# A change to a kernel

A Trainium2 kernel in Tile. Each change is traced through the code before it is run; then its result is given, and at the end why.

## The inputs

From the reference program:

~~~python
D_MODEL = 1024
BATCH = 1
SEQ = 256
DEPTH = 4
HEAD_DIM = 64
ROT_DIM = HEAD_DIM // 4
ROPE_THETA = 500000.0
N_MIXERS = 3
A_HEADS = D_MODEL // HEAD_DIM
A_KV_HEADS = 4
A_WINDOW = 128
WIN_BLK = 128
B_HEADS = D_MODEL // HEAD_DIM
B_GROUPS = ((128, 1), (512, 4), (2048, 16))
C_HEADS = D_MODEL // HEAD_DIM
MOBA_BLOCK = 256
MOBA_TOPK = 3
MOBA_QCHUNK = 16
D_FF = ((8 * D_MODEL + 3 * 256 - 1) // (3 * 256)) * 256
DN_ALPHA = (2 * DEPTH) ** 0.25
DN_BETA = (8 * DEPTH) ** -0.25
LN_EPS = 1e-5
NEG = -1e30
DEPTH_2 = 2
MEM_TOKENS = 256
N_BRANCH = 4
BRANCH_DIM = 512
CONV_DIM = 512
CONV_WIDTH = 3
DSA_HEADS = 8
DSA_HEAD_DIM = 64
IDX_HEADS = 8
IDX_DIM = 64
TOPK_MAX = 256
Q_BLOCK = 128
HG_HEADS = 4
HG_DK = 128
HG_DV = 128
HG_CHUNK = 64
MEM_HEADS = 4
MEM_HEAD_DIM = 128
ROT_DIM_2 = DSA_HEAD_DIM // 4
FFN_DIM = ((8 * D_MODEL // 3 + 255) // 256) * 256
EPS = 1e-6
IN_COLS = sum(SPLIT_SIZES)
_drawn_inputs = setup_inputs
def setup_inputs(seed=0):
    out = dict(first_inputs(seed))
    for name, value in second_inputs(seed + 1).items():
        if name != "x":
            out[name + "_2"] = value
    return out
def setup_inputs(seed=0):
    import zlib
    import numpy as np
    out = dict(_drawn_inputs(seed))
    spreads = {}
    factors = {'a_b_qkv': 2.876,
     'a_sinks': 5.562,
     'dsa_q_norm_2': 8.0,
     'dsa_k_norm_2': 8.0,
     'hgrn_lower_bounds_2': 4.111,
     'hgrn_out_norm_2': 5.581,
     'mem_norm_2': 8.0,
     'mem_q_norm_2': 8.0,
     'mem_k_norm_2': 8.0,
     'norm_ffn_2': 2.752}
    for name, (base, spread) in spreads.items():
        noise = np.random.default_rng([zlib.crc32(name.encode()), seed]).standard_normal(out[name].shape)
        drawn = base * np.exp(spread * noise) if base else spread * noise
        out[name] = __import__('jax').numpy.asarray(drawn.astype(out[name].dtype))
    for name, factor in factors.items():
        out[name] = (out[name] * factor).astype(out[name].dtype)
    return out
~~~

## The kernel

This version passes the check below. Parts that the changes do not touch are left out, as marked.

~~~python
import heapq
from contextlib import ExitStack
import numpy as np
import concourse.bass as bass
import concourse.tile as tile
from concourse import bacc, bass_utils, mybir
F32 = mybir.dt.float32
F32R = mybir.dt.float32r
I32 = mybir.dt.int32
AF = mybir.ActivationFunctionType
ALU = mybir.AluOpType
AX = mybir.AxisListType
P = 128
S = 256
D = 1024
NT = S // P
# ... lines 17 to 23 left out
EPS = 1e-6
NEG = -1e30
RAW = 4
# ... lines 27 to 34 stand in the diff
ORD = ("idx", "iq", "dq", "mq", "cx", "cc", "cb")
BC = 2
# ... lines 37 to 43 stand in the diff
PTN = 2
MM = 3
XT = 8
# ... lines 47 to 50 left out
class Event:
    def __init__(self, flow):
        self.flow, self.time, self.waiters = flow, None, []
    def set(self, time=None):
        self.time = self.flow.cur if time is None else time
        for g in self.waiters:
            self.flow.at(self.time, g)
        self.waiters = []
class Buf:
    def __init__(self, slots, t):
        self.slots, self.t, self.also = slots, t, None
    def __getitem__(self, k):
        return self.t[k]
    def free(self, time=None):
        f = self.slots.flow
        f.at(f.cur if time is None else time, lambda: self.slots.release(self.t))
        if self.also:
            self.also.free(time)
class Slots:
    def __init__(self, flow, n, make, back=None):
        self.flow, self.n, self.make, self.back, self.waiters = flow, n, make, back, []
    def want(self, *args):
        return (self, args)
    def two(self, *args):
        return (self, (2, args))
    def take(self, args):
        if args and args[0] == 2:
            return [self.take(args[1]) for _ in range(2)] if self.n > 1 else None
# ... lines 79 to 81 left out
    def release(self, t):
# ... lines 83 to 85 left out
        while self.waiters:
            got = self.take(self.waiters[0][1])
            if got is None:
                break
            self.flow.resume(self.waiters.pop(0)[0], got)
class Flow:
    LAT = 250.0
    def __init__(self):
        self.now = self.cur = 0.0
        self.heap, self.asks, self.seq = [], [], 0
        self.busy = dict(act=0.0, dve=0.0, pool=0.0, dma=0.0)
        self.table = None
        self.idle = {"act": [], "dve": []}
# ... lines 99 to 104 stand in the diff
    def spawn(self, gen):
        self.at(self.cur, gen)
    def resume(self, gen, value=None):
        try:
            while True:
                got = gen.send(value)
                value = None
                if isinstance(got, float):
                    if got <= self.cur:
                        continue
                    self.at(got, gen)
                elif isinstance(got, Event):
                    if got.time is None:
                        got.waiters.append(gen)
                    elif got.time <= self.cur:
                        continue
                    else:
                        self.at(got.time, gen)
                elif got[0] in self.idle:
                    self.seq += 1
                    self.idle[got[0]].append((got[1], self.seq, self.cur, gen))
                    if len(self.idle[got[0]]) == 1:
# ... lines 127 to 133 stand in the diff
                        value = slots.take(args)
                        if value is not None:
                            continue
                    slots.waiters.append((gen, args))
# ... lines 138 to 140 left out
    def rank(self, ask):
        r = ask[0]
        if r == (5, 0) and self.lag > self.limit:
# ... lines 144 to 150 stand in the diff
        able = [a for a in asks if not hold or a[0] <= 0 or self.cur >= a[2] + PATIENCE]
        best = min(able, key=lambda a: (-1 if a[0] == 1 and self.stock < LOW else a[0], a[1]), default=None)
        if self.busy[eng] > self.cur + SLACK:
            again = self.busy[eng] - SLACK
        elif best is None:
            again = self.cur + 200.0
        else:
            asks.remove(best)
            self.resume(best[3])
            again = max(self.cur, self.busy[eng] - SLACK)
        if asks:
            self.at(again, lambda: self.grant(eng))
    def run(self):
        while self.heap or self.asks:
            while self.heap and self.heap[0][0] <= self.now:
                time, _, what = heapq.heappop(self.heap)
                self.cur = max(time, self.cur)
                if callable(what):
                    what()
# ... lines 170 to 176 stand in the diff
            elif self.heap:
                self.now = self.heap[0][0]
    def op(self, eng, ns):
        end = max(self.busy[eng], self.cur) + ns
        self.busy[eng] = end
        return end + self.LAT
    def act(self, n, table=None):
        ns = n / 1.2 + 120
        if table is not None and table != self.table:
# ... lines 186 to 192 left out
    def pe(self, ns):
        while self.spans and self.spans[0][1] < self.now - 3413:
            self.spans.pop(0)
        share = sum(b - max(a, self.now - 3413) for a, b in self.spans) / 3413
        self.cold = share < 0.97 if self.cold else share < 0.35
        if self.cold:
            ns *= 2
        if self.spans and self.spans[-1][1] == self.now:
            self.spans[-1][1] += ns
        else:
            self.spans.append([self.now, self.now + ns])
        self.now += ns
        self.cur = self.now
        return self.now + PELAT
# ... lines 207 to 209 left out
    def free(self):
        self.h.free()
        self.l.free()
# ... lines 213 to 225 left out
class Net:
    def __init__(self, nc, tc, ctx, t_in, out):
# ... lines 228 to 232 left out
        sb, ps = pool("work"), pool("psum", space=bass.MemoryType.PSUM)
        def slots(tag, n, p=sb):
            return Slots(f, n, lambda shape, dt=F32: p.tile(shape, dt, tag=tag, name=self.nm(tag), bufs=n))
        self.raw = slots("raw", RAW)
        wh, wl = slots("wh", WSP), slots("wl", WSP)
        self.wsp = Slots(f, WSP, lambda shape: (wh.make(shape, F32R), wl.make(shape, F32R)))
        self.xs = slots("x", 4)
        self.xT = slots("xT", XT)
        self.bc = slots("bc", BC)
        self.s = slots("s", SLOTS)
        self.sc = self.pieces("sc", SCN)
        self.pT = self.pieces("pT", PTN)
        self.mm = slots("mm", MM, ps)
        self.acc = slots("acc", 8 - MM, ps)
        self.sm = pool("small", 4)
        self.lead = Slots(f, MM - 1, lambda: None)
        self.turns = Slots(f, 2, lambda _: None)
        self.octets = Slots(f, OCT, lambda _: None)
        self.quads = Slots(f, QUADS, lambda _: None)
        self.plan, self.groups, self.rows = [], {}, {}
    def pieces(self, tag, n):
        buf = self.const.tile([P, n * 1560], F32, name=tag)
        def cut(w):
            left = [buf[:, k * w:(k + 1) * w] for k in range(n * 1560 // w)]
            return Slots(self.f, len(left), lambda: left.pop(0), left.append)
        return {w: cut(w) for w in (520, 1560)}
    def room(self, slots, n):
        return slots[520 if n <= 256 else 1560].want()
# ... lines 261 to 266 stand in the diff
    def small(self, shape, tag):
        return self.sm.tile(shape, F32, tag=tag, name=self.nm(tag))
    def event(self):
        return Event(self.f)
    def group(self, key, w, *ranges, rows=256):
        g = [Piece(self.f, [w[k:k + rows, a:b].rearrange("(k p) c -> p k c", p=P) for a, b in ranges])
             for k in range(0, w.shape[0], rows)]
        assert key not in self.groups
        self.groups[key] = g
        self.plan += g
    def loader(self):
        nc = self.nc
        for piece in self.plan:
            shape = [P, piece.srcs[0].shape[1], sum(s.shape[2] for s in piece.srcs)]
            raw = yield self.raw.want(shape)
            at = 0
            for src in piece.srcs:
                nc.sync.dma_start(raw[:, :, at:at + src.shape[2]], src)
                at += src.shape[2]
            self.f.spawn(self.split(piece, raw, shape, self.f.op("dma", shape[1] * shape[2] * 1.45) + 1800))
    def split(self, piece, raw, shape, arrival):
        nc, f = self.nc, self.f
        yield arrival
        piece.buf = yield self.wsp.want(shape)
        h, l = piece.buf.t
        yield "act", 1
        nc.scalar.copy(h[:], raw[:])
        end = f.act(shape[1] * shape[2])
        piece.hready.set(end)
# ... lines 296 to 298 left out
        end = f.dve(shape[1] * shape[2])
        raw.free(end)
        piece.ready.set(end)
        f.stock += 1
    def dense(self, t, xt, key, ps):
        nc, f = self.nc, self.f
        n, pieces = ps.shape[-1], self.groups[key]
        last = 2 * len(pieces) - 1
        left, todo = [3] * len(pieces), [3] * (last + 1)
        waiting, there = [], lambda ev: ev is None or ev.time is not None and ev.time <= f.cur
        count = 0
        def product(a, b, j, k):
# ... lines 311 to 317 stand in the diff
        def flush():
            for w in [w for w in waiting if there(w[0])]:
                waiting.remove(w)
                product(*w[1:])
        for j, piece in enumerate(pieces):
            yield piece.hready
            h, l = piece.buf.t
            for k in (2 * j, 2 * j + 1):
# ... lines 326 to 333 left out
                waiting += [(piece.ready, xt.h, l, j, k), (part(xt.levs), xt.l, h, j, k)]
# ... lines 335 to 339 left out
        return f.now + PELAT
# ... lines 341 to 343 left out
    def proj(self, t, xt, key, n=512):
        lead = None if t == NT - 1 else (yield self.lead.want())
        ps = yield self.mm.want([P, 512])
        ps.also = lead
        end = yield from self.dense(t, xt, key, ps[:, :n])
        return ps, end
    def turn(self, blocks, rank):
        nc = self.nc
        ps = yield self.acc.want([P, 512])
        yield "pe", rank
        for j, b in enumerate(blocks):
# ... lines 355 to 357 left out
    def turned(self, blocks, dst, rank):
        n = len(blocks)
        ps = yield from self.turn(blocks, rank)
        p3 = ps[:, :n * P].rearrange("p (j t) -> p j t", j=n)
        busy = self.f.busy
        if max(busy["act"], self.f.cur) < max(busy["dve"], self.f.cur) + AUTO:
            self.nc.scalar.copy(dst, p3)
            end = self.f.act(n * P)
        else:
            self.nc.vector.tensor_copy(dst, p3)
# ... lines 368 to 370 left out
    def parts(self, h, l, blocks, rank, hev=None, lev=None):
        n = len(blocks)
        ps = yield from self.turn(blocks, rank)
        p3 = ps[:, :n * P].rearrange("p (j t) -> p j t", j=n)
        self.nc.scalar.copy(h, p3)
        end = self.f.act(n * P)
        if hev:
            hev.set(end)
        yield end
        self.nc.vector.tensor_sub(l, p3, h)
        end = self.f.dve(n * P)
        ps.free(end)
        if lev:
            lev.set(end)
# ... lines 385 to 392 left out
    def parts_x(self, x, rank, hurried=False, late=0.0, then=None):
# ... lines 394 to 407 left out
    def add_row(self, key, row, n=D):
# ... lines 409 to 419 left out
    def setup(self):
# ... lines 421 to 424 left out
        for z, nme in enumerate(("positions", "positions_2")):
# ... lines 426 to 472 left out
        self.roped.set(f.dve(400))
# ... lines 474 to 476 left out
    def rotate(self, q, nh, tab):
# ... lines 478 to 480 left out
        a, b = a[:, :nh, :], b[:, :nh, :]
        c = tab[:, 0].rearrange("p a e -> p (a e)")[:, None, :].to_broadcast([P, nh, 16])
        eng.tensor_tensor(a, q[:, :, 0:16], c, op=ALU.mult)
        eng.tensor_tensor(b[:, :, 0:8], q[:, :, 8:16], tab[:, 1, 0][:, None, :].to_broadcast([P, nh, 8]), op=ALU.mult)
        eng.tensor_tensor(b[:, :, 8:16], q[:, :, 0:8], tab[:, 1, 1][:, None, :].to_broadcast([P, nh, 8]), op=ALU.mult)
        eng.tensor_tensor(q[:, :, 0:16], a, b, op=ALU.add)
        self.f.dve(nh * 16)
# ... lines 488 to 544 stand in the diff
        for z, s in enumerate(scs):
            if max(f.busy["act"], first) < f.busy["dve"] + SCA:
                nc.scalar.mul(s[:, :n], s[:, :n], l[:, z:z + 1])
                ends.append(f.act(n))
# ... lines 549 to 576 stand in the diff
        for c in range(2):
            self.group((i, "q", c), w, (c * 512, c * 512 + 512))
    def shared_a(self, i, j):
        sh = dict(kT=[None] * NT, v=[None] * NT, kv=[self.event() for _ in range(NT)], left=[NT])
# ... lines 581 to 583 left out
    def mixer_a(self, i, j, t, xt, sh):
        nc, f = self.nc, self.f
        ps, end = yield from self.proj(t, xt, (i, "kv"))
        f.spawn(self.kv_a(t, i, ps, end, sh))
        qT = [None] * 2
        qe = [self.event() for _ in range(2)]
        for c in range(2):
            ps, end = yield from self.proj(t, xt, (i, "q", c))
            f.spawn(self.q_a(t, i, c, ps, end, sh, qT, qe[c]))
# ... lines 593 to 598 left out
        for c in range(2):
            yield qe[c]
            f.spawn(self.octet_a(t, c, qT, sh, m, l, oT, oT.evs[c]))
        f.spawn(self.after_a(sh, oT.evs))
        return oT
    def after_a(self, sh, evs):
        for ev in evs:
            yield ev
        sh["left"][0] -= 1
        if sh["left"][0] == 0:
            for z in sh["kT"] + sh["v"]:
                z.free()
    def kv_a(self, t, i, ps, end, sh):
# ... lines 612 to 620 left out
        end = f.dve(256)
# ... lines 622 to 632 left out
        sh["kv"][t].set()
    def q_a(self, t, i, c, ps, end, sh, qT, ev):
# ... lines 635 to 639 left out
        end = f.dve(512)
# ... lines 641 to 649 left out
        ev.set()
    def octet_a(self, t, c, qT, sh, m, l, oT, done):
# ... lines 652 to 658 stand in the diff
            h = 8 * c + hh
            r = slice((hh % 2) * HD, (hh % 2) * HD + HD)
            g = h // 4
            heads.append(([qT[c][r, hh // 2, :]],
# ... lines 663 to 670 stand in the diff
    def finish_heads(self, ops, nb, oT, k0, hev, lev):
        nc, f = self.nc, self.f
        p3 = ops[:, :nb * P].rearrange("p (j t) -> p j t", j=nb)
        h, l = oT.h[:, k0:k0 + nb, :], oT.l[:, k0:k0 + nb, :]
        nc.scalar.copy(h, p3)
        end = f.act(nb * P)
        if hev:
            hev.set(end)
        yield end
        nc.vector.tensor_sub(l, p3, h)
        end = f.dve(nb * P)
        ops.free(end)
        lev.set(end)
# ... lines 684 to 691 left out
    def shared_bc(self, ng):
        e = lambda: [[self.event() for _ in range(NT)] for _ in range(4)]
        return dict(v={}, qk={}, ready=e(), count=[[0] * NT for _ in range(4)], heads=[0] * 4)
    def mixer_bc(self, i, mask_ids, t, xt, sh):
# ... lines 696 to 699 left out
        for qd in range(4):
            sh["count"][qd][t] = ng + (ng if qd % 2 == 0 else 0)
            for g in range(ng):
                if qd % 2 == 0:
                    ps, end = yield from self.proj(t, xt, (i, "v", qd, g))
                    f.spawn(self.v_bc(t, qd, g, ps, end, sh))
                ps, end = yield from self.proj(t, xt, (i, "qk", qd, g))
                f.spawn(self.qk_bc(t, qd, g, ps, end, sh, tab))
            f.spawn(self.quad(t, qd, mask_ids, sh, oT))
        xt.free()
        return oT
    def arrived(self, t, qd, sh):
        sh["count"][qd][t] -= 1
        if sh["count"][qd][t] == 0:
            sh["ready"][qd][t].set()
# ... lines 715 to 719 left out
        end = f.act(512)
# ... lines 721 to 729 left out
        end = f.act(512)
# ... lines 731 to 738 left out
    def quad(self, t, qd, mask_ids, sh, oT):
# ... lines 740 to 746 left out
            yield oT.evs[qd - 1]
        m = self.small([P, 4], "m4")
# ... lines 749 to 755 stand in the diff
        else:
            split = [range(g, min(g + 2, ng)) for g in range(0, ng, 2)]
        heads = []
        for hh in range(4):
            r = slice((hh % 2) * HD, (hh % 2) * HD + HD)
            banks = []
            for gs in split:
                a, b = mask_ids[gs[0]], mask_ids[gs[-1]] + 1
                mask = self.masks[:, a:b, P:] if t == 0 else self.masks[:, a:b, :].rearrange("p g s -> p (g s)")
                if t == 0 and ng == 1:
                    mask = self.masks[:, a, P:]
                banks.append(([(g, sh["qk"][qd, g, u][r, 2 + hh // 2, :]) for g in gs for u in ts], mask))
# ... lines 768 to 775 stand in the diff
            for g in range(ng):
                for u in range(NT):
# ... lines 778 to 783 left out
    def square(self, out, src, acc, bias=0.0):
        self.nc.scalar.activation(out, src, AF.Square, scale=1.0 / 32, bias=bias, accum_out=acc)
        return self.f.act(out.shape[-1] + 220)
    def norm(self, t, r, old, gb, st):
# ... lines 788 to 804 left out
        halves = [slice(0, 512), slice(512, 1024)]
        def center():
            for hs in halves:
# ... lines 808 to 819 left out
        for hs in halves:
# ... lines 821 to 825 left out
    def resid(self, t, r, c, x, alpha, ps, end, st):
        nc, f = self.nc, self.f
        kind, acc = st or ("", None)
# ... lines 829 to 832 left out
        nc.vector.scalar_tensor_tensor(r[:, cs], x[:, cs], alpha, ps[:], op0=ALU.mult, op1=ALU.add,
                                       accum_out=acc[:, c:c + 1] if kind == "sum" else None)
        end = f.dve(512)
        ps.free(end)
        if kind == "bn":
            if t:
                yield "dve", 0
            nc.vector.bn_stats(acc[:, c, :], r[:, cs])
            end = f.dve(512)
        elif kind == "sq":
            yield end
            end = self.square(x[:, cs], r[:, cs], acc[:, c:c + 1])
# ... lines 845 to 885 left out
    def ffn(self, t, i, xt):
        f = self.f
        hid = {}
        acc = []
        for ch in range(6):
# ... lines 891 to 893 left out
            hid[ch] = [self.event()]
            if n == 512:
                ev = [self.event()]
                f.spawn(self.silu(t, n, g, end, ev))
                u, end = yield from self.proj(t, xt, (i, "u", ch))
                f.spawn(self.hidden(t, n, u, u[:], end, ev, hid[ch]))
            else:
                xt.free()
                ev = [self.event()]
                f.spawn(self.silu(t, n, g, end, ev, True))
                f.spawn(self.hidden(t, n, g, g[:, 256:512], end, ev, hid[ch]))
            if ch > 0:
                yield from self.down(t, i, ch - 1, hid.pop(ch - 1), acc)
        return (yield from self.down(t, i, 5, hid.pop(5), acc))
    def silu(self, t, n, g, end, ev, keep=False):
# ... lines 909 to 912 left out
        end = f.act(n, "silu")
        if not keep:
            g.free(end)
        ev.append(b)
        ev[0].set(end)
    def hidden(self, t, n, u, us, end, ev, hid):
# ... lines 919 to 923 left out
        end = f.dve(n)
# ... lines 925 to 932 left out
        hid[0].set()
    def down(self, t, i, ch, hid, acc):
        nc, f = self.nc, self.f
        yield hid[0]
        if not acc:
            for c in range(2):
                acc.append((yield self.acc.want([P, 512])))
# ... lines 940 to 942 left out
        ends = []
        for c in range(2) if ch == 5 else (None,):
            for k, piece in enumerate(pieces):
                yield piece.ready
                wh, wl = piece.buf.t
                for cc in (0, 1) if c is None else (c,):
                    cs = slice(cc * 512, cc * 512 + 512)
                    a = acc[cc][:]
                    yield "pe", (5, t)
# ... lines 952 to 958 stand in the diff
        hh.free()
        hl.free()
        return acc, ends
    def add_norm(self, t, i, acc, ends, sh):
# ... lines 963 to 966 left out
        for c in range(2):
            ev = self.event()
            evs.append(ev)
            f.spawn(self.then(self.resid(t, r, c, self.x[t], ALPHA, acc[c], ends[c], st), ev))
# ... lines 971 to 977 left out
    def weights(self):
# ... lines 979 to 999 left out
        for li in range(DEPTH_2):
            key = ("h", li)
            if li:
                self.add_row((key, "mnorm"), self.i["mem_norm_2"])
            self.add_row((key, "norm"), self.i["norm_mix_2"][li])
            self.add_row((key, "norm2"), self.i["norm_ffn_2"][li])
            self.weights_hybrid(li)
    def tokens(self, t):
        nc, f = self.nc, self.f
        xt = yield from self.parts_x(self.x[t], (0, t))
        for i in range(DEPTH):
# ... lines 1011 to 1014 left out
            if kind == 0:
                f.spawn(self.prescale(t, i, xt))
# ... lines 1017 to 1025 left out
            acc, ends = yield from self.ffn(t, i, xt)
# ... lines 1027 to 1045 left out
        end = self.f.dve(1100)
# ... lines 1047 to 1054 left out
        self.seg1, self.ends = (self.masks[:, k:k + 2, :].rearrange("p a s -> p (a s)") for k in (2, 4))
# ... lines 1056 to 1087 left out
        ps = yield self.acc.want([P, 512])
# ... lines 1089 to 1109 left out
        self.at = c([P, 4, P], "at")
# ... lines 1111 to 1153 left out
        end = self.root(ss[:], 1)
# ... lines 1155 to 1203 left out
    def hybrid(self, t, li):
        nc, f = self.nc, self.f
        key = ("h", li)
# ... lines 1207 to 1263 left out
        acc, ends = yield from self.ffn(t, key, ft)
# ... lines 1265 to 1267 left out
        for c in range(2):
            ev = self.event()
            evs.append(ev)
            f.spawn(self.then(self.resid(t, r, c, self.x[t], 1.0, acc[c], ends[c], st), ev))
        for c, ev in enumerate(evs):
# ... lines 1273 to 1278 left out
    def idx(self, t, ps, end, sh):
# ... lines 1280 to 1285 left out
        kk, v, iw = keep[:, 0:256].rearrange("p (a s) -> p a s", a=2), keep[:, 256:320], keep[:, 320:328]
# ... lines 1287 to 1290 left out
        nc.vector.tensor_scalar(iw, ps[:, 3 * HD:3 * HD + 8], float(8 ** -0.5), None, op0=ALU.mult)
# ... lines 1292 to 1302 left out
        sh["kk"][t] = (kk[:, 0, :], kk[:, 1, :], v, iw, keep)
        sh["idx"][t].set()
    def select(self, t, ps, end, sh):
# ... lines 1306 to 1309 left out
        end = f.act(512)
# ... lines 1311 to 1317 left out
            yield sh["idx"][u]
        n = (t + 1) * P
        b = yield self.s.want([P, 2, S])
        sum_, score = b[:, 0, :n], b[:, 1, :n]
        iw = sh["kk"][t][3]
        for h in range(0, 8, 2):
# ... lines 1324 to 1330 stand in the diff
                    nc.tensor.matmul(pss[z][:, u * P:(u + 1) * P], iq[r, h // 2, :], sh["kk"][u][1][r, :],
                                     start=True, stop=True)
            end = f.pe(2 * SB * (t + 1))
            for z in range(2):
                f.spawn(self.score(t, h + z, n, pss[z], end, rels[z], sum_, iw, rel if z else None))
        iq.free()
        yield f.now + 2500
        nc.vector.tensor_add(score, sum_, self.masks[:, 1, (1 - t) * P:])
        f.dve(n)
        cur = score
        for _ in range(8):
            m8 = self.small([P, 8], "m8")
            nc.vector.max(m8[:], cur)
            f.dve(n)
            nc.vector.match_replace(sum_, m8[:], cur, NEG)
            cur = sum_
            yield f.dve(n) - f.LAT
        nc.vector.tensor_tensor(score, sum_, score, op=ALU.is_equal)
        f.dve(n)
        nc.vector.tensor_scalar(score, score, NEG, None, op0=ALU.mult)
        yield f.dve(n)
        sh["sel"][t] = (score, b)
        sh["selr"][t].set()
    def score(self, t, h, n, ps, end, rel, sum_, iw, piece):
        nc, f = self.nc, self.f
        yield end
        nc.scalar.activation(rel[:, :n], ps[:, :n], AF.Relu, scale=0.125)
        end = f.act(n)
        ps.free(end)
        yield end
        if h == 0:
            nc.vector.tensor_scalar(sum_, rel[:, :n], iw[:, h:h + 1], None, op0=ALU.mult)
        else:
            nc.vector.scalar_tensor_tensor(sum_, rel[:, :n], iw[:, h:h + 1], sum_, op0=ALU.mult, op1=ALU.add)
        end = f.dve(n + 66)
        if piece:
            piece.free(end)
    def sparse(self, t, ps, end, sh):
        nc, f = self.nc, self.f
        yield end
        q = yield self.s.want([P, 8, HD])
        yield from self.rms_heads(q[:], ps[:], 8, HD, sh["gq"])
# ... lines 1373 to 1380 left out
        sel, b = sh["sel"][t]
        m = self.small([P, 8], "dm")
# ... lines 1383 to 1397 stand in the diff
        sh["left"]["kk"] -= 1
        if sh["left"]["kk"] == 0:
# ... lines 1400 to 1413 left out
    def lift(self, t, li, n, ht, merged, sh, new=False):
        nc, f = self.nc, self.f
        for c in range(2):
            cs = slice(c * 512, (c + 1) * 512)
            ps, end = yield from self.proj(t, ht, (("h", li), "gate", n, c))
            ev = [self.event()]
            f.spawn(self.gate(ps, end, ev))
# ... lines 1421 to 1423 left out
            f.spawn(self.merge(ps, end, ev, merged, cs, new))
        y.free()
        sh["lifted"][n, t].set()
    def gate(self, ps, end, ev):
# ... lines 1428 to 1431 left out
        end = f.act(512, "sigmoid")
        ps.free(end)
        ev.append(g)
        ev[0].set(end)
    def merge(self, ps, end, ev, merged, cs, new):
# ... lines 1437 to 1440 left out
        dst = merged[:, cs] if new else g[:]
        nc.vector.tensor_mul(dst, g[:], ps[:])
        end = f.dve(512)
# ... lines 1444 to 1449 left out
    def memory(self, u, li, sh, mt, ready):
# ... lines 1451 to 1463 left out
        ready.set()
    def memory_kv(self, li, sh, mt, ready):
        for ev in ready:
            yield ev
        for c in range(2):
            for u in range(NT):
                yield self.groups[("h", li), "mem", c][0].ready
                ps, end = yield from self.proj(NT + u, mt[u], (("h", li), "mem", c))
                self.f.spawn((self.memory_k, self.memory_v)[c](u, ps, end, sh))
                if c == 1:
                    mt[u].free()
    def memory_k(self, u, ps, end, sh):
# ... lines 1476 to 1483 left out
        sh["mkr"][u].set()
    def memory_v(self, u, ps, end, sh):
# ... lines 1486 to 1488 left out
        end = self.f.act(512)
        ps.free(end)
        sh["mv"][u] = v
        sh["mvr"][u].set(end)
    def recall(self, t, ps, end, sh):
# ... lines 1494 to 1507 left out
        ops = yield self.acc.want([P, 512])
        left = [2, self.event()]
        for h in range(0, 4, 2):
            f.spawn(self.recall_two(t, h, qT, sh, ops, l[:, h:h + 2], m[:, h:h + 2], left))
        yield left[1]
        turn.free()
        qT.free()
        sh["left"]["mem"] -= 1
        if sh["left"]["mem"] == 0:
# ... lines 1517 to 1519 left out
    def recall_two(self, t, h0, qT, sh, ops, l, m, left):
        nc, f = self.nc, self.f
        scale = float(P ** -0.5)
# ... lines 1523 to 1534 stand in the diff
        yield f.dve(1)
        for z, s in enumerate(self.halves(sc, S)):
            nc.scalar.activation(s[:, :S], ps[:, z * S:(z + 1) * S], AF.Exp, scale=scale, bias=m[:, z:z + 1],
                                 accum_out=l[:, z:z + 1])
# ... lines 1539 to 1552 stand in the diff
        yield end
        a = yield self.s.want([P, 512])
        nc.scalar.copy(a[:], ps[:])
        end = f.act(512)
        ps.free(end)
        hold.append(a)
        hold[0].set(end)
    def conv_v(self, t, ps, end, hold, sh):
# ... lines 1561 to 1565 left out
        end = f.dve(512)
# ... lines 1567 to 1578 left out
        sh["ur"][t].set()
    def conv(self, t, li, ps, end, sh):
# ... lines 1581 to 1585 left out
        end = f.act(512)
# ... lines 1587 to 1598 left out
        ps = yield from self.turn([a[:, b * P:(b + 1) * P] for b in range(4)], (1, t))
# ... lines 1600 to 1602 left out
        end = f.dve(512)
        ps.free(end)
        if t == 0:
            f.spawn(self.after(sh["ur"][1], u))
# ... lines 1607 to 1613 left out
        end = f.dve(512)
        y.free(end)
        sh["y"][0, t].set(end)
# ... lines 1617 to 1634 left out
        for src, dst in zip(sg, (f3, kT[:])):
# ... lines 1636 to 1642 left out
    def hg_q(self, t, li, ps, end, ev, sh):
# ... lines 1644 to 1647 left out
        end = f.act(512, "silu")
# ... lines 1649 to 1653 left out
        ev.append(qT)
        ev[0].set()
    def hg_i(self, t, li, ps, end, ev, sh):
# ... lines 1657 to 1660 left out
        end = f.act(512)
        ps.free(end)
        ev.append(v)
        ev[0].set(end)
    def hg_g(self, t, li, ps, end, ev, sh):
# ... lines 1666 to 1669 left out
        end = f.act(512, "silu")
# ... lines 1671 to 1673 left out
        ev.append(g)
        ev[0].set(f.pool(512))
    def hgrn(self, t, li, ev, sh):
# ... lines 1677 to 1682 left out
        _, fT, kT = ev["f"]
        if t == 0 and li == 0:
            for z in (self.seg1, self.ends):
                nc.gpsimd.memset(z, 0.0)
            nc.gpsimd.memset(self.ends[:, 31::32], 1.0)
# ... lines 1688 to 1698 left out
        V.tensor_tensor_scan(dn[:, ::-1], fT[:, 1:513][:, ::-1], self.ends[:, ::-1], 0.0, ALU.mult, ALU.add)
# ... lines 1700 to 1714 left out
        one = lambda z, half: z[:, :, half, 31:32].to_broadcast([P, 8, 32])
        mul(qs5[:, :, 0], q5[:, :, 0], i5[:, :, 0])
        mul(qs5[:, :, 1], q5[:, :, 1], up5[:, :, 1])
        mul(i5[:, :, 0], k5[:, :, 0], dn5[:, :, 0])
        mul(i5[:, :, 1], k5[:, :, 1], i5[:, :, 1])
# ... lines 1720 to 1729 stand in the diff
        mul(dn5[:, :, 0], i5[:, :, 0], one(up5, 1))
        dl = self.small([P, 8], "dl8")
# ... lines 1732 to 1738 left out
        at = self.at
        V.copy_predicated(at[:], self.causal[:][:, None, :].to_broadcast([P, 4, P]), ps[:].rearrange("p (h t) -> p h t", h=4))
# ... lines 1741 to 1755 left out
        for c in range(2):
            if (t, c) == (NT - 1, 1):
# ... lines 1758 to 1767 stand in the diff
                                       op0=ALU.mult, op1=ALU.add)
                end = f.dve(P + 60)
# ... lines 1770 to 1772 left out
            states.append(st)
        ken.free()
# ... lines 1775 to 1781 stand in the diff
                nc.tensor.matmul(ops[c * HD:(c + 1) * HD, hs], qi[:, h, c * HD:(c + 1) * HD], states[c][:, h],
                                 start=True, stop=False)
            nc.tensor.matmul(ops[:, hs], at[:, h, :], v[:, h, :], start=False, stop=True)
        end = f.pe(1950)
# ... lines 1786 to 1789 left out
        sh["hg"][t].set()
# ... lines 1791 to 1796 left out
        end = f.dve(512)
# ... lines 1798 to 1802 left out
        sh["y"][2, t].set()
    def run(self):
# ... lines 1805 to 1807 left out
        f.spawn(self.load_x())
# ... lines 1809 to 1816 left out
def mask_table():
    q = np.arange(P)[:, None] + P
    k = np.arange(S)[None, :]
# ... lines 1820 to 1826 left out
def kernel(**a):
# ... lines 1828 to 1833 left out
    t_in = {k: nc.dram_tensor(k, list(v.shape), mybir.dt.from_np(v.dtype), kind="ExternalInput").ap()
            for k, v in arrays.items()}
    out = nc.dram_tensor("out", [1, S, D], F32, kind="ExternalOutput").ap()
# ... lines 1837 to 1841 left out
~~~

## The check

Each version is built for the chip and then run in the instruction-level simulator with its race detector on. The run must end, and the outputs must be finite and agree with the reference within bounds. A version can fail by a data race, a semaphore race, a deadlock, NaN or inf, wrong values, a read of memory that it has not written, or a refusal by the build. The simulator fills memory that was never written with NaN and refuses most reads of bytes that still belong to an earlier tile. Tile gives a tile its slot at its first write; tiles of one tag take their slots in the order in which the code first writes them, while other ready work may be reordered; a deadlock over slots is found when the kernel is built.

## Change 1, to the kernel above

~~~diff
--- before.py
+++ after.py
@@ -27,8 +27,9 @@
 WSP = 8
 SLACK = 150.0
 PELAT = 200.0
-SB = 217
+SB = 112
 PV = 135
+SWITCH = 300.0
 LAGS = {"a": 4, "bc": 3, "out": 5, "ffn": 2, "end": 6, "in": 5, "out2": 3}
 ENDCH = 4
 HOT = "iq"
@@ -37,7 +38,7 @@
 LOW = 0
 LNS = ("bn", "bn")
 AUTO = -200.0
-OCT = 1
+OCT = 2
 QUADS = 2
 SCA = 600.0
 SCN = 2
@@ -99,6 +100,7 @@
         self.cold, self.spans = True, []
         self.urgent = self.stock = self.lag = 0
         self.soon, self.limit = False, 4
+        self.full = False
     def at(self, time, what):
         self.seq += 1
         heapq.heappush(self.heap, (time, self.seq, what))
@@ -127,7 +129,7 @@
                         self.at(self.cur, lambda e=got[0]: self.grant(e))
                 elif got[0] == "pe":
                     self.seq += 1
-                    self.asks.append((got[1], self.seq, gen, self.cur))
+                    self.asks.append((got[1], self.seq, gen, len(got) > 2))
                 else:
                     slots, args = got
                     if not slots.waiters:
@@ -144,7 +146,13 @@
             r = (6, 0)
         elif r[0] == 5 and r[1] >= NT and self.soon:
             r = (4, r[1])
-        return r, ask[1]
+        return r, not (self.full and ask[3]), ask[1]
+    def pick(self):
+        best = min(self.asks, key=self.rank)
+        if best[3] and not self.full:
+            self.pe(SWITCH)
+        self.full = best[3]
+        return best
     def grant(self, eng):
         asks = self.idle[eng]
         hold = self.urgent and self.stock >= STOCK
@@ -170,7 +178,7 @@
                 else:
                     self.resume(what)
             if self.asks:
-                ask = min(self.asks, key=self.rank)
+                ask = self.pick()
                 self.asks.remove(ask)
                 self.cur = self.now
                 self.resume(ask[2])
@@ -261,6 +269,10 @@
     def halves(self, sc, n):
         w = 260 if n <= 256 else 780
         return [sc[:, z * w:(z + 1) * w] for z in range(2)]
+    def several(self, slots, n, k):
+        if k == 2 or n <= P:
+            return [(yield self.room(slots, n))]
+        return (yield slots[520].two())
     def nm(self, s):
         self.n += 1
         return f"{s}_{self.n}"
@@ -311,7 +323,7 @@
             nonlocal count
             count += 1
             nc.tensor.matmul(ps, a[:, k, :], b[:, k % 2, :], start=count == 1, stop=count == 3 * (last + 1))
-            f.pe(max(n, 384) / 2.4 + 2.5)
+            f.pe(max(n / 2.4 * 1.0625, 112.0))
             todo[k] -= 1
             if todo[2 * j] == todo[2 * j + 1] == 0:
                 pieces[j].used(t)
@@ -488,57 +500,69 @@
         self.f.dve(nh * 8)
         self.f.dve(nh * 8)
         return self.f.dve(nh * 16) + 300
-    def heads(self, t, two, l, m, left):
-        nc, f = self.nc, self.f
-        nb = len(two[0][2])
+    def heads(self, t, some, l, m, left):
+        nc, f = self.nc, self.f
+        nh, nb = len(some), len(some[0][2])
         n = nb * P
-        sc = yield self.room(self.sc, n)
-        scs = self.halves(sc, n)
+        sc = yield from self.several(self.sc, n, nh)
+        if nh == 4 and nb == 1:
+            scs = [sc[0][:, z * 130:(z + 1) * 130] for z in range(nh)]
+        else:
+            scs = [x for piece in sc for x in self.halves(piece, n)]
         w = n
-        if two[0][5] is not None:
+        if some[0][5] is not None:
             w = n + 1
-            for head, s in zip(two, scs):
+            for head, s in zip(some, scs):
                 nc.gpsimd.tensor_copy(s[:, n:w], head[5])
         at = 0
-        ends = [0.0, 0.0]
-        for j in range(len(two[0][1])):
-            both = [head[1][j] for head in two]
-            wb = len(both[0][0]) * P
-            pss = yield self.acc.two([P, 512])
-            yield "pe", (1, t)
-            for b in range(len(both[0][0])):
-                for head, (ks, _), ps in zip(two, both, pss):
-                    g, k = ks[b]
-                    nc.tensor.matmul(ps[:, b * P:(b + 1) * P], head[0][g], k, start=True, stop=True)
-            yield f.pe(2 * SB * len(both[0][0]))
-            for z, (head, (ks, mask), ps, s) in enumerate(zip(two, both, pss, scs)):
+        ends = [0.0] * nh
+        for j in range(len(some[0][1])):
+            of_all = [head[1][j] for head in some]
+            wb = len(of_all[0][0]) * P
+            per = 512 // wb if nh == 4 else 1
+            if nh // per == 1:
+                banks = [(yield self.acc.want([P, 512]))]
+            else:
+                banks = yield self.acc.two([P, 512])
+            pss = [banks[z // per][:, (z % per) * wb:(z % per + 1) * wb] for z in range(nh)]
+            yield "pe", (1, t), True
+            for z in range(0, nh, 2):
+                for b in range(len(of_all[0][0])):
+                    for head, (ks, _), ps in list(zip(some, of_all, pss))[z:z + 2]:
+                        g, k = ks[b]
+                        nc.tensor.matmul(ps[:, b * P:(b + 1) * P], head[0][g], k, start=True, stop=True)
+            yield f.pe(nh * SB * len(of_all[0][0]))
+            for z, (head, (ks, mask), ps, s) in enumerate(zip(some, of_all, pss, scs)):
                 mz = m[:, z:z + 1]
-                src, dst = ps[:, :wb], s[:, at:at + wb]
+                src, dst = ps, s[:, at:at + wb]
                 if len(mask.shape) == 3:
                     src, dst = (x.rearrange("p (g s) -> p g s", g=mask.shape[1]) for x in (src, dst))
                 nc.vector.tensor_tensor_reduce(dst, src, mask, -0.125, head[4] if j == 0 else mz,
                                                ALU.add, ALU.min, accum_out=mz)
                 ends[z] = f.dve(wb + 40)
-                ps.free(ends[z])
+                if z % per == per - 1:
+                    banks[z // per].free(ends[z])
             at += wb
         for z, s in enumerate(scs):
             yield ends[z]
             nc.scalar.activation(s[:, :w], s[:, :w], AF.Exp, scale=-1.0, bias=m[:, z:z + 1], accum_out=l[:, z:z + 1])
             end = f.act(n + 220, "exp")
         yield end
-        pT = yield from self.shares(t, sc, n, l)
-        yield "pe", (1, t)
-        for b in range(nb):
-            for z, head in enumerate(two):
-                nc.tensor.matmul(head[3], head[2][b], pT[:, (z * nb + b) * P:(z * nb + b + 1) * P],
-                                 start=b == 0, stop=b == nb - 1)
-        f.pe(2 * PV * nb)
-        pT.free(f.now)
+        pTs = yield from self.shares(t, sc, scs, n, l)
+        yield "pe", (1, t), True
+        for z0 in range(0, nh, 2):
+            for b in range(nb):
+                for z in (z0, z0 + 1):
+                    head, q = some[z], z * nb + b
+                    pT = pTs[q // 4][:, q % 4 * P:(q % 4 + 1) * P] if len(pTs) > 1 else pTs[0][:, q * P:(q + 1) * P]
+                    nc.tensor.matmul(head[3], head[2][b], pT, start=b == 0, stop=b == nb - 1)
+        f.pe(nh * PV * nb)
+        for pT in pTs:
+            pT.free(f.now)
         self.through(left)
-    def shares(self, t, sc, n, l):
-        nc, f = self.nc, self.f
-        nb = n // P
-        scs = self.halves(sc, n)
+    def shares(self, t, sc, scs, n, l):
+        nc, f = self.nc, self.f
+        nb, nh = n // P, len(scs)
         nc.vector.reciprocal(l, l)
         first = f.dve(8)
         ends = []
@@ -549,28 +573,33 @@
             else:
                 nc.vector.tensor_scalar(s[:, :n], s[:, :n], l[:, z:z + 1], None, op0=ALU.mult)
                 ends.append(f.dve(n))
-        pT = yield self.room(self.pT, n)
+        pTs = yield from self.several(self.pT, n, nh)
         blocks = [(s[:, b * P:(b + 1) * P], end) for s, end in zip(scs, ends) for b in range(nb)]
         evs = []
-        for g in range(0, 2 * nb, 4):
+        for g in range(0, nh * nb, 4):
             some = blocks[g:g + 4]
             yield max(end for _, end in some)
             ev = self.event()
             evs.append(ev)
+            pT, at = (pTs[g // 4], 0) if len(pTs) > 1 else (pTs[0], g)
             f.spawn(self.then(self.turned([b for b, _ in some],
-                                          pT[:, g * P:(g + len(some)) * P].rearrange("p (j t) -> p j t", t=P),
+                                          pT[:, at * P:(at + len(some)) * P].rearrange("p (j t) -> p j t", t=P),
                                           (1, t)), ev))
         for ev in evs:
             yield ev
-        sc.free()
-        return pT
+        for z in sc:
+            z.free()
+        return pTs
     def through(self, left):
         left[0] -= 1
         if left[0] == 0:
             left[1].set(self.f.now + 260)
-    def by_two(self, t, heads, l, m, left):
-        for h in range(0, len(heads), 2):
-            self.f.spawn(self.heads(t, heads[h:h + 2], l[:, h:h + 2], m[:, h:h + 2], left))
+    def by_some(self, t, heads, l, m):
+        k = 4 if len(heads[0][2]) <= 2 else 2
+        left = [len(heads) // k, self.event()]
+        for h in range(0, len(heads), k):
+            self.f.spawn(self.heads(t, heads[h:h + k], l[:, h:h + k], m[:, h:h + k], left))
+        return left[1]
     def weights_a(self, i, j):
         w = self.i["a_w_qkv"][j]
         self.group((i, "kv"), w, (D, D + 512))
@@ -652,7 +681,6 @@
         nc, f = self.nc, self.f
         turn = yield self.octets.want(None)
         ops = yield self.acc.want([P, 512])
-        left = [4, self.event()]
         ts = range(t + 1)
         heads = []
         for hh in range(8):
@@ -663,8 +691,7 @@
                           [([(0, sh["kT"][u][r, g, :]) for u in ts], self.masks[:, 0, (1 - t) * P:])],
                           [sh["v"][u][:, g, :] for u in ts], ops[r, (hh // 2) * P:(hh // 2 + 1) * P],
                           sh["nsink"][:, h:h + 1], sh["nsink"][:, h:h + 1]))
-        self.by_two(t, heads, l[:, 8 * c:8 * c + 8], m[:, 8 * c:8 * c + 8], left)
-        yield left[1]
+        yield self.by_some(t, heads, l[:, 8 * c:8 * c + 8], m[:, 8 * c:8 * c + 8])
         turn.free()
         qT[c].free()
         yield from self.finish_heads(ops, 4, oT, 4 * c, done, oT.levs[c])
@@ -749,7 +776,6 @@
         l = self.small([P, 4], "l4")
         turn = yield self.quads.want(None)
         ops = yield self.acc.want([P, 512])
-        left = [2, self.event()]
         ts = range(t + 1)
         if t == 0:
             split = [range(ng)]
@@ -768,8 +794,7 @@
             heads.append(([sh["qk"][qd, g, t][r, hh // 2, :] for g in range(ng)], banks,
                           [sh["v"][qd // 2, g, u][:, 4 * (qd % 2) + hh, :] for g in range(ng) for u in ts],
                           ops[r, (hh // 2) * P:(hh // 2 + 1) * P], -NEG, None))
-        self.by_two(t, heads, l[:], m[:], left)
-        yield left[1]
+        yield self.by_some(t, heads, l[:], m[:])
         turn.free()
         sh["heads"][qd] += 1
         if sh["heads"][qd] == NT:
@@ -952,7 +977,7 @@
                     nc.tensor.matmul(a, hh[:, k, :], wh[:, 0, cs], start=ch == 0 and k == 0, stop=False)
                     nc.tensor.matmul(a, hh[:, k, :], wl[:, 0, cs], start=False, stop=False)
                     nc.tensor.matmul(a, hl[:, k, :], wh[:, 0, cs], start=False, stop=ch == 5 and k == nk - 1)
-                    end = f.pe(648)
+                    end = f.pe(690)
                 if c != 0:
                     piece.used(t)
             ends.append(end)
@@ -1324,7 +1349,7 @@
             rel = yield self.room(self.sc, n)
             rels = self.halves(rel, n)
             pss = yield self.acc.two([P, 512])
-            yield "pe", (1, t)
+            yield "pe", (1, t), True
             for u in range(t + 1):
                 for z in range(2):
                     r = slice(z * HD, z * HD + HD)
@@ -1383,15 +1408,13 @@
         l = self.small([P, 8], "dl")
         turn = yield self.turns.want(None)
         ops = yield self.acc.want([P, 512])
-        left = [4, self.event()]
         ts = range(t + 1)
         heads = []
         for h in range(8):
             r = slice((h % 2) * HD, (h % 2) * HD + HD)
             heads.append(([qT[r, h // 2, :]], [([(0, sh["kk"][u][0][r, :]) for u in ts], sel)],
                           [sh["kk"][u][2] for u in ts], ops[r, (h // 2) * P:(h // 2 + 1) * P], -NEG, None))
-        self.by_two(t, heads, l[:], m[:], left)
-        yield left[1]
+        yield self.by_some(t, heads, l[:], m[:])
         turn.free()
         qT.free()
         b.free()
@@ -1523,12 +1546,12 @@
         rank = (1, t)
         sc = yield self.room(self.sc, S)
         ps = yield self.acc.want([P, 512])
-        yield "pe", rank
+        yield "pe", rank, True
         for z in range(2):
             for u in range(NT):
                 nc.tensor.matmul(ps[:, (NT * z + u) * P:(NT * z + u + 1) * P], qT[:, h0 + z, :],
                                  sh["mk"][u][:, h0 + z, :], start=True, stop=True)
-        yield f.pe(2 * SB * NT)
+        yield f.pe(4 * SB * NT)
         nc.vector.tensor_reduce(m, ps[:].rearrange("p (z s) -> p z s", z=2), AX.X, ALU.max)
         f.dve(2 * S)
         nc.vector.tensor_scalar(m, m, -scale, None, op0=ALU.mult)
@@ -1539,14 +1562,14 @@
             end = f.act(S + 220, "exp")
         ps.free(end)
         yield end
-        pT = yield from self.shares(t, sc, S, l)
-        yield "pe", rank
+        pT, = yield from self.shares(t, [sc], self.halves(sc, S), S, l)
+        yield "pe", rank, True
         for z in range(2):
             h = h0 + z
             for b in range(NT):
                 nc.tensor.matmul(ops[:, h * P:(h + 1) * P], sh["mv"][b][:, h, :],
                                  pT[:, (NT * z + b) * P:(NT * z + b + 1) * P], start=b == 0, stop=b == NT - 1)
-        pT.free(f.pe(2 * SB * NT))
+        pT.free(f.pe(4 * SB * NT))
         self.through(left)
     def conv_u(self, t, ps, end, hold):
         nc, f = self.nc, self.f
@@ -1720,10 +1743,10 @@
         yield f.busy["dve"] + f.LAT
         ks = inv[:].rearrange("p (h t) -> p h t", h=4)
         ps = yield self.acc.want([P, 512])
-        yield "pe", (1, t)
+        yield "pe", (1, t), True
         for h in range(4):
             nc.tensor.matmul(ps[:, h * P:(h + 1) * P], ks[:, h, :], qs[:, h, :], start=True, stop=True)
-        end = f.pe(4 * SB)
+        end = f.pe(8 * SB)
         mul(q5[:, :, 0], q5[:, :, 0], up5[:, :, 0])
         mul(q5[:, :, 1], qs5[:, :, 1], one(up5, 0))
         mul(dn5[:, :, 1], k5[:, :, 1], dn5[:, :, 1])
@@ -1758,10 +1781,10 @@
                 break
             ps = yield self.acc.want([P, 512])
             rr = slice(c * HD, (c + 1) * HD)
-            yield "pe", (1, t)
+            yield "pe", (1, t), True
             for h in range(4):
                 nc.tensor.matmul(ps[:, h * P:(h + 1) * P], ken[rr, h, :], v[rr, h, :], start=True, stop=True)
-            yield f.pe(4 * SB)
+            yield f.pe(8 * SB)
             s2 = yield self.s.want([P, 4, P])
             for h in range(4):
                 V.scalar_tensor_tensor(s2[:, h], st[:, h], dl[:, 2 * h + c:2 * h + c + 1], ps[:, h * P:(h + 1) * P],
@@ -1775,7 +1798,7 @@
         sh["st"] = st
         sh["state"][t].set()
         ops = yield self.acc.want([P, 512])
-        yield "pe", (1, t)
+        yield "pe", (1, t), True
         for h in range(4):
             hs = slice(h * P, (h + 1) * P)
             for c in range(2):
~~~

### Trace

1. The diff, hunk by hunk.
- Constants: `SB` 217 to 112, new `SWITCH`, `OCT` 1 to 2 (octets in flight, each with one `acc` bank as `ops`).
- `Flow`: new `full`, a flag in each `asks` tuple, `pick()`, and a longer `rank` key. This alters issue order only.
- `several`: one `room`, or two 520-wide pieces of `sc` or `pT`.
- `dense`: cost only.
- `heads`: four heads per call when nb <= 2. `sc` is cut into 130- or 260-wide parts, and `banks`/`pss` put `per` heads in one PSUM bank. The PV loop goes by pairs over `pTs`.
- `shares`: takes `scs`, returns a list. `by_some` replaces `by_two` and builds `left`.
- `octet_a`, `quad`, `sparse`: callers of `by_some`.
- `down`: cost 690. `select`, `recall_two`, `hgrn`: the third element `True` and costs; `recall_two` unpacks one `pT`.

2. Scheduler. `yield "pe", (1, t), True` gives length 3, so the flag is True; other asks have length 2 and give False. `rank` returns (tuple, bool, seq), always comparable. `pick` may call `self.pe(SWITCH)`, which only moves the model clock. The ask is still in `self.asks` when it is removed. Is `full` read before it is set? `self.full = False` closes that.

3. `several`. For k=4, n=256 it yields `slots[520].two()`, which is (slots, (2, ())). `take` recurses with `()`, and `make` is a lambda without arguments. `SCN` and `PTN` are 2, so each 520 cut has 2*1560//520 = 6 parts, and two are obtainable. An octet spawns 2 calls, so two octets ask for 8 `sc` parts; three calls run and the fourth waits. Is there a hold-and-wait cycle? The order is `sc`, then `acc`, then `pT`. Each `turn` of a `pT` holder asks only for one `acc` bank, and six `pT` parts serve three calls. No cycle there.

4. Widths. With nb=1, nh=4, the parts are 130 wide: 4*130 = 520, and the sink column makes w=129, which fits. With nb=2, the halves are 260 wide and w=257 fits. With nb=3 or 6, k=2 and the halves are 780 wide, for n=384 or 768. All columns read by `Exp` over `:w` are written: `:n` by the reduce and `n:w` by the gpsimd copy.

5. `pTs` index. With nb=2, nh=4, blocks 0..7 run z-major. `shares` writes blocks 0-3 to `pTs[0]` and 4-7 to `pTs[1]`. The reader's q = z*2+b uses `q // 4` and `q % 4`; q=5 is head 2, block 1, in part 1 at column 128, as written. With nb=1, one part holds 512 columns. With nh=2, nb=6, one part holds 12*128 = 1536 <= 1560. `recall_two` passes nh=2, so its one-element unpack holds.

6. Event counts. Octet and sparse: 8 heads, k=4, `left` = 2, two calls of `through`. Quad with nb <= 2: `left` = 1; with nb 3 or 6: 2. Every call decrements once. `yield self.by_some(...)` yields an Event, which `resume` handles.

7. `OCT` = 2 against 5 `acc` banks (8 - `MM`). Two octets hold 2 `ops` banks and 3 stay. Can token 0 in `ffn` hold two more while token 1's octets need `two()`? Two 512-wide gate and two up groups over D=1024, in pieces of 256 rows, make 16 pieces before the first `down` takes its `acc`. `WSP` = 8, and a piece must be used by both tokens, so token 1 is already past attention. In the other direction, token 0's next octets may wait on token 1's `ffn`, but at t=0 one bank suffices (wb=128) and token 1 does not wait for token 0. No cycle is shown.

8. PSUM placement in `heads`. At t=1 in mixer A: wb=256, `per = 512 // wb` = 2, nh//per = 2, so two banks. `pss[z] = banks[z // per][...]` gives z=0 bank 0 columns 0:256, z=1 bank 0 columns 256:512, z=2 and z=3 bank 1. At t=0: wb=128, per=4, and `self.acc.want` gives one bank to all four heads.

9. What feeds those writes? `octet_a` sets `r = slice((hh % 2) * HD, (hh % 2) * HD + HD)` and passes `qT[c][r, hh // 2, :]` with `kT[u][r, g, :]`. Head 0 contracts over partitions 0-63 and head 1 over 64-127, so the row tiles start at 0 and 64. The output of each covers 128 partitions, which is all four quadrants.

10. Issue order at t=1: the z=0 pair, b=0: head 0 into bank 0 columns 0:128 from rows 0-63, then head 1 into bank 0 columns 256:384 from rows 64-127; b=1 the same at 128:256 and 384:512. The pair z=2 repeats this in bank 1. At t=0 all four matmuls alternate row tiles in one bank. Does anything sit between two neighbours? The inner loop emits only `nc.tensor.matmul`; there is no wait on another engine and no change of bank inside a pair.

11. Is queue order enough? The Trainium skill (PSUM page) states that different row tiles may not access one PSUM bank at once, that software must keep them apart, and that two TensorE writes from different row tiles of one tiling mode into one bank × quadrant raise the collision error. The TensorE page states that matmuls in distinct row groups run concurrently, starting about 4 ns apart. Both bank and quadrants coincide here. In-order completion does not stop the overlap.

12. Did the removed code have this pairing? It took `self.acc.two([P, 512])` and zipped `two, both, pss`, so head 0 wrote one bank and head 1 the other: each row tile had its own tile. `select` still does so with `pss[z]` and `r = slice(z * HD, z * HD + HD)`. The new map `z // per` places both row tiles in one bank; the separation is lost.

13. Does the framework order it? Tile gives two TensorE instructions queue order only, which excludes exactly the row-tile case, and the bank is one tile. No semaphore therefore arises. `quad` with nb <= 2 and `sparse` have the same `r` pattern and the same fault. Groups with nb of 3 or 6 keep nh=2, per=1 and two banks, so they are clean.

14. PV loop. `head[0:3]` contracts over 128 partitions; `head[3]` is `ops[r, ...]`, so pair members are column tiles in different quadrants of one bank. Each pair finishes both blocks before the next pair's `start`, so written bits are not lost mid-group. Closed by `for z0 in range(0, nh, 2)` being outermost.

15. DVE reads. `banks[z // per].free` comes at the last head of the bank, after every reduce of it. Each score slice is a single start/stop product, so a later `start=True` clears bits and not data. Closed.

16. Weighing. Slots, widths, indices and event counts close. The fault that remains is the score products: rows 0-63 and 64-127 writing one bank back to back with no order beyond the queue. It is met on the first attention heads of four and on every schedule, since neighbours in one emission loop are never separated. Numerically the result would be right if the two were serial, so whether it fails rests on the bank conflict being reported. The forecast is a PSUM bank conflict.

Verdict before the run: it fails with a data race (chance of passing: 30 in 100).

### Result

The version failed with a data race.

~~~text
PsumBankConflict: PSUM bank conflict (core 0): PE WRITE(acc_90_446) and the earlier PE WRITE(acc_90_446) both use PSUM bank 6, partitions 0-31, and nothing orders them: the earlier instruction is PE instruction #152 and engine PE is only synchronized with PE instructions through #123. PSUM collision: two Tensor Engine matmuls from different row tiles (stationary operands at SBUF partitions 0 and 64, tiling mode 64x128) write the same PSUM bank quadrant (partitions 0-127 and 0-127) without ordering. The PE array runs different row tiles of one tiling mode concurrently; on trn2 this is NRT error 1004 (PSUM_COLLISION) at 4 or more fp32 columns per matmul and silently wrong sums at 1-2 columns.
Prior Instruction I-452 :  PE Matmult out=[dt.float32@acc_90_446_set:[[512, 128], [1, 128]]] in=[dt.float32@s_52_302_set:[[512, 64], [1, 128]], dt.float32@s_69_370_set:[[512, 64], [1, 128]]] start_tensor_calc=True stop_tensor_calc=True tile_size=(64, 128) tile_position=(0, 0) 
Current Instruction I-453 :  PE Matmult out=[dt.float32@acc_90_446_set+128:[[512, 128], [1, 128]]] in=[dt.float32@s_52_302_set+32768:[[512, 64], [1, 128]], dt.float32@s_69_370_set+32768:[[512, 64], [1, 128]]] start_tensor_calc=True stop_tensor_calc=True tile_size=(64, 128) tile_position=(64, 0) 
~~~

## Trying a fix

Steps 10 to 12 found it: I-452 and I-453 are the t=0 pair, rows 0 and 64, writing `acc_90_446` at columns 0 and 128 of bank 6. A repair can give each row tile its own bank, mapping by `z % 2`, in `heads`, which serves all callers.

~~~diff
--- before.py
+++ after.py
@@ -520,10 +520,6 @@
             of_all = [head[1][j] for head in some]
             wb = len(of_all[0][0]) * P
-            per = 512 // wb if nh == 4 else 1
-            if nh // per == 1:
-                banks = [(yield self.acc.want([P, 512]))]
-            else:
-                banks = yield self.acc.two([P, 512])
-            pss = [banks[z // per][:, (z % per) * wb:(z % per + 1) * wb] for z in range(nh)]
+            banks = yield self.acc.two([P, 512])
+            pss = [banks[z % 2][:, (z // 2) * wb:(z // 2 + 1) * wb] for z in range(nh)]
             yield "pe", (1, t), True
             for z in range(0, nh, 2):
@@ -541,6 +537,6 @@
                                                ALU.add, ALU.min, accum_out=mz)
                 ends[z] = f.dve(wb + 40)
-                if z % per == per - 1:
-                    banks[z // per].free(ends[z])
+                if z >= nh - 2:
+                    banks[z % 2].free(ends[z])
             at += wb
         for z, s in enumerate(scs):
~~~

Even heads now write one bank from rows 0-63 and odd heads the other from rows 64-127. Four heads have wb of at most 256, so two slices fit 512 columns, and each bank is freed after its last reduce. The risk is slots: t=0 again needs two of five `acc` banks while two octets hold one each. Twelve projection pieces against `WSP` = 8 keep the other token's `ffn` away, so a deadlock seems unlikely. Chance of passing: 82 in 100.

The patched version gave wrong values.

~~~text
output 0 (1, 256, 1024): relative error 5.608e-02 (under 2e-2 is asked for); farthest at (0, 195, 714): -12.43913459777832 for -8.400166511535645
~~~

### A second try, on top of the first

The run shows the bank conflict gone; a fault that it hid now shows. The message gives only 5.608e-02 against 2e-2, farthest at token 195, so the place is inferred. `select` spawns eight `score` calls that fill `sum_`, then reads it after `yield f.now + 2500`, a guess. The `SB` hunk (217 to 112) set it off: at t=1 a pair's PE cost falls from 868 to 448, while its two Relus cost about 667 and its updates 644. A queued ACT therefore likely lets `tensor_add` and `match_replace` come before the last updates, which then corrupt the selection. Tile keeps that wrong order, so no race is reported. A repair can count the eight updates; among printed lines, no other shared result is awaited by a fixed delay alone.

~~~diff
--- before.py
+++ after.py
@@ -1341,4 +1341,5 @@
         b = yield self.s.want([P, 2, S])
         sum_, score = b[:, 0, :n], b[:, 1, :n]
+        left = [8, self.event()]
         iw = sh["kk"][t][3]
         for h in range(0, 8, 2):
@@ -1354,7 +1355,7 @@
             end = f.pe(2 * SB * (t + 1))
             for z in range(2):
-                f.spawn(self.score(t, h + z, n, pss[z], end, rels[z], sum_, iw, rel if z else None))
+                f.spawn(self.score(t, h + z, n, pss[z], end, rels[z], sum_, iw, rel if z else None, left))
         iq.free()
-        yield f.now + 2500
+        yield left[1]
         nc.vector.tensor_add(score, sum_, self.masks[:, 1, (1 - t) * P:])
         f.dve(n)
@@ -1373,5 +1374,5 @@
         sh["sel"][t] = (score, b)
         sh["selr"][t].set()
-    def score(self, t, h, n, ps, end, rel, sum_, iw, piece):
+    def score(self, t, h, n, ps, end, rel, sum_, iw, piece, left):
         nc, f = self.nc, self.f
         yield end
@@ -1387,4 +1388,5 @@
         if piece:
             piece.free(end)
+        self.through(left)
     def sparse(self, t, ps, end, sh):
         nc, f = self.nc, self.f
~~~

Each of the eight `score` calls now counts down after its update of `sum_` is emitted, so `tensor_add` follows all of them on any schedule. The calls ask for no slot once spawned, so the event must come and no deadlock is added. The bank map by `z % 2` stays. The remaining risk is that the wrong values arise elsewhere, in `merge` or `hgrn`, whose ordering partly rests on left-out lines. Chance of passing: 66 in 100.

The patched version passed the check.

The pass confirms that once `tensor_add` waits for all eight updates, the values agree; not run on a chip. It cures both faults, giving up the single bank for four heads at t=0. "Its updates 644" is not a cost: 644 adds the arguments of two `f.dve(n + 66)` calls, and `dve` is left out. That `SB` alone set it off was not tested. `lift` sets `lifted` without awaiting `merge`; its readers are left out.

## Why change 1 failed

Two rules decide the case. The first is on the Trainium skill's PSUM page: different row tiles of one tiling mode may not write one bank × quadrant at the same time, and software must keep them apart; queue order does not separate them. Before the change, `zip(two, both, pss)` over `acc.two` gave each row tile its own bank.

The second concerns emission order. Tile orders accesses to a tile as the code writes them, so a reader written before the last update keeps that wrong order without a race. Whatever reads `sum_` must be written after every `score` update. Only the modelled delay of 2500 protected that, and it was enough on the old schedule; the event counted by `through` holds on any schedule.

A chip would be harmed by both: at 128 columns per matmul the page gives error 1004, and the wrong order would be in the program itself.

The trace in hindsight. The forecast was right. Steps 8 to 11 decided it: the `z // per` map, the alternating `r`, and the rule that queue order does not separate row tiles of one tiling mode.

Step 16 is false in that the result "would be right if the two were serial": with the bank conflict gone, the values were still wrong. Step 1 says of the scheduler hunk that it "alters issue order only", and the costs are treated likewise, but `select` relied on a modelled time, so issue order and cost could change values.

Step 7's "token 1 does not wait for token 0" holds at most for the `ffn` it speaks of, not for the octets: `octet_a` reads `sh["kT"][u]` and `sh["v"][u]` for `u in ts`, and at t = 1 `ts` is 0 and 1. Its "one bank suffices" no longer holds in the patched version, which takes two at t = 0.

Step 14 is false in "`head[0:3]` contracts over 128 partitions": only the PV product of `head[2][b]` with `pT` does. Its conclusion about the PV loop is not affected.

The patched version keeps `OCT = 2` and passed, so the deadlock doubts of steps 3 and 7 are settled for it. The repaired `heads` also covers `quad` and `sparse` (step 13).

To carry over. When a change packs several small-K matmul outputs into fewer PSUM banks, list the stationary operand's start partition for each output. On trn2, products from different row tiles of one tiling mode that write the same quadrants need separate banks, a real wait or an explicit drain, even when their columns are disjoint. When a change alters modelled costs or issue order, look for code that awaits another generator's writes by a fixed delay, and let it wait until all of them have been emitted instead.
